# A change to a kernel

A Trainium2 kernel in raw Bass. Each change is traced through the code before it is run; then its result is given, and at the end why.

## The inputs

From the reference program:

~~~python
D_MODEL = 1024
BATCH = 1
SEQ = 512
DEPTH = 1
EPS = 1e-6
NEG = -1e30
A_HEADS = 8
A_KV_HEADS = 2
A_HEAD_DIM = 64
WINDOW = 128
BLOCK = 128
N_BUCKETS = 32
MAX_DISTANCE = 128
B_HEADS = 8
Q_LORA = 384
KV_LORA = 256
NOPE_DIM = 64
ROPE_DIM = 32
V_DIM = 64
ROPE_THETA = 10000.0
A_WIDTH = A_HEADS * A_HEAD_DIM
B_WIDTH = B_HEADS * V_DIM
MIX_WIDTH = A_WIDTH + B_WIDTH
IN_SPLITS = (A_WIDTH, A_KV_HEADS * A_HEAD_DIM, A_KV_HEADS * A_HEAD_DIM, Q_LORA, KV_LORA, ROPE_DIM)
IN_WIDTH = sum(IN_SPLITS)
N_EXPERTS = 16
EXPERT_FF = 1024
CAPACITY_FACTOR = 2
GRID_W = 64
CTX_LEN = 256
N_MIXERS = 2
A_HEADS_2 = 4
A_DK = 128
A_DV = 256
N_DIR = 2
CHUNK = 64
D_FF = 2816
A_PROJ = 2 * A_HEADS_2 * A_DK + A_HEADS_2 * A_DV + D_MODEL + 2 * N_DIR * A_HEADS_2
N_A = sum(1 for i in range(DEPTH) if i % N_MIXERS == 0)
N_B = DEPTH - N_A
_drawn_inputs = setup_inputs
def setup_inputs(seed=0):
    out = dict(first_inputs(seed))
    for name, value in second_inputs(seed + 1).items():
        if name != "x":
            out[name + "_2"] = value
    return out
def setup_inputs(seed=0):
    import zlib
    import numpy as np
    out = dict(_drawn_inputs(seed))
    spreads = {}
    factors = {'a_sink': 8.0,
     'b_mod_2': 3.183,
     'g_mix_2': 3.853,
     'g_ffn_2': 5.35,
     'a_head_gain_2': 8.0,
     'f_b_conv_2': 8.0}
    for name, (base, spread) in spreads.items():
        noise = np.random.default_rng([zlib.crc32(name.encode()), seed]).standard_normal(out[name].shape)
        drawn = base * np.exp(spread * noise) if base else spread * noise
        out[name] = __import__('jax').numpy.asarray(drawn.astype(out[name].dtype))
    for name, factor in factors.items():
        out[name] = (out[name] * factor).astype(out[name].dtype)
    return out
~~~

## The kernel

This version passes the check below. Parts that the changes do not touch are left out, as marked.

~~~python
from contextlib import ExitStack
import math
import numpy as np
import concourse.bass as bass
from concourse import mybir
F32 = mybir.dt.float32
F32R = mybir.dt.float32r
ALU = mybir.AluOpType
ACT = mybir.ActivationFunctionType
AX = mybir.AxisListType
P = 128
S = 512
D = 1024
NT = S // P
KD = D // P
# ... lines 16 to 22 left out
NEXP, CAP, PAIRS = 16, 64, 8
# ... lines 24 to 27 left out
CTXN = 256
# ... lines 29 to 33 left out
SLOT = 2048
RINGN = 16
NCHUNK = 24 * PAIRS
# ... lines 37 to 45 left out
SHARED = {
# ... lines 47 to 51 left out
    "pe_moe": "x_pe_posb x_pe_g x_pe_xe x_pe_xT x_pe_aT x_pe_sc x_used pe_cx pe_pgc",
    "act_moe": "x_sil x_aT x_xe_a x_xT_a x_ye_a x_yhi cx_hh cx_wh cxe wg_hi gpc",
    "dve_moe": "x_selcur x_onehot x_GT x_xe_d x_xT_d x_gcol x_act x_ye_d x_ylo x_add cx_hl cx_wl wg_lo",
# ... lines 55 to 90 left out
    def inc(self, name, key=0, by=1):
        shared = SEM_OF.get(name, name)
        self.count[shared] = self.count.get(shared, 0) + by
        self.here[name, key] = self.count[shared]
        return self.sem(name), by
    def at(self, name, key=0):
        return self.sem(name), self.value(name, key)
# ... lines 98 to 123 left out
def program(nc, I, out, known):
# ... lines 125 to 129 left out
    with ctx:
        M = Marks(nc, ctx, known)
        inc, at = M.inc, M.at
        base = -(-nc.sbuf_base // 32) * 32
        SB = ctx.enter_context(nc.sbuf_tensor("sb", [P, WORDS], F32))
        def place(name, off, n, dtype):
            return nc.alloc_sbuf_tensor_at(name, [P, n], dtype, offset=base + 4 * off)
        R_LOW = place("r_low", 0, 12288, F32R)
        R_MID = place("r_mid", 12288, 12288, F32R)
        R_TOP = place("r_top", T16, 9728, F32R)
        R_ACT = place("r_act", QKV + 3072, 5120, F32R)
        R_H = place("r_h", QKV, 6144, F32R)
        RAW = place("raw", 0, 12288, F32)
        CONV = place("conv", SPARE, 3 * S, F32)
# ... lines 144 to 152 left out
        def view(v, *shape):
            return v.rearrange("p (a b) -> p a b", a=shape[0])
# ... lines 155 to 181 left out
        wg = view(place("gate_weights", where[0], KD * 16, F32)[:, :], KD)
# ... lines 183 to 195 left out
        R_MOD = place("r_mod", MODROW, 3 * HALF, F32R)
        assert where[0] <= T16, where[0] - T16
        hot, outside, bvec = modrow[:, 0, :], modrow[:, 1, :], modrow[:, 2, :]
        w_in, w_in_lo, w_in_hi = (view(v[:, 0:KD * 1440], KD) for v in (RAW, R_LOW, R_MID))
        w_qb = sb(W_QB, 3, 768)
        w_kvb = sb(W_KVB, 2, 1024)
        w_o = view(place("raw_o", W_O, KD * D, F32)[:, :], KD)
        w_mod = [sb(o, 3072) for o in (0, 3072, 6144, W_O, W_O + 3072)]
        x_res = sb(XR, NT, D)
        xT_hi = [place(f"r_xhi{k}", T16 + k * S, S, F32R) for k in range(KD)]
        xT_lo = [place(f"r_xlo{k}", QKV + k * S, S, F32R) for k in range(KD)]
# ... lines 207 to 209 left out
        zr = sb(Z + NT * QKW, NT, ZR)
        cqT = sb(Z, 5, S)
        qTa = sb(QKV, 4, S)
        kz = sb(QKV + 2048, 2, S)
        bias = sb(QKV + 4096, AH, 384)
        pA = sb(XR, 8, 384)
        ptA = sb(T16 + 2048, 4, 384)
        oT = view(place("x_ot", T16, KD * S, F32)[:, :], KD)
        wo_hi, wo_lo = view(R_LOW[:, 0:KD * D], KD), view(R_MID[:, 4096:4096 + KD * D], KD)
        oT_hi = [R_LOW[:, 8192 + k * S:8192 + (k + 1) * S] for k in range(4)] \
            + [place(f"r_oh{k}", o, S, F32R)[:, :] for k, o in enumerate((Z + 4096, Z + 4608, Z + 5120, SPARE))]
        oT_lo = [R_TOP[:, k * S:(k + 1) * S] for k in range(KD)]
        qb = sb(QKV, NT, 768)
        kb = sb(QKV + 3072, NT, 768)
        vb = sb(QKV + 6144, NT, 512)
        pB = [sb(o, S) for o in (SPARE, SPARE + S, SPARE + 2 * S, Z + 4096)]
        pT = [[sb(XR + 2048 * g + 1024 * e, NT, 256) for e in range(2)] for g in range(2)]
        sqB = [sb(XR + 2560, 1280), sb(XR + 1024, 1280)]
        rope_t = sb(XR, 4 * 128)
        qkT_hi, qkT_lo = ([[place(f"r_{part}{j}{h}", o + 1024 * n + 512 * j, S, F32R)[0:BW, :] for j in range(2)]
                           for h, o in enumerate((Z, Z + 2048, RING + 6 * SLOT, RING + 7 * SLOT))] for n, part in enumerate(("bh", "bl")))
        sqA = sb(9216, 2, 4, P)
        sumO = sb(10240, 2, S)
        sqG = sb(11264, 2, 256)
        rO = mxA[:, 0:8]
        h2 = sb(Z, NT, D)
        h2T = sb(QKV + 4096, 2, KD, P)
        g2row = sb(QKV + 6144, D)
        junk2 = sb(SPARE + 512, D)
        lpart = [sb(SPARE + 1536 + P * i, P) for i in range(2)]
        lsel = max8.rearrange("p a b -> p (a b)")
        wr_g = csil
        rows16 = sb(Z + 4096, 2, S)
        scan16, work = rows16[0:16, 0, :], rows16[0:16, 1, :]
        sel = sb(SPARE, S)[0:16, :]
# ... lines 245 to 251 stand in the diff
        def ring_before(c):
# ... lines 253 to 260 stand in the diff
        selcur = place("r_selcur", SELCUR, P, F32R)[0:16, :]
        h2hi = [place(f"r_h2hi{t}", QKV + t * D, D, F32R) for t in range(NT)]
        h2lo = [place(f"r_h2lo{t}", Z + t * D, D, F32R) for t in range(NT)]
        xeT = sb(Z + 4096, 2, KD, CAP)
        YEHI, YE = QKV + 4096, QKV + 5120
        yehi = place("r_yehi", YEHI, D, F32R)
        yelo = place("r_yelo", YE, D, F32R)
        ye = sb(YE, D)
        xe = place("x_rows", YEHI, D, F32)
        actT = [sb(Z + 4096, 4, P), sb(Z + 5120, 4, P)]
        GT = place("r_gt", SPARE, S, F32R)
        sil = act = sb(SPARE + 512, S)
        onehot = view(place("r_onehot", SPARE + 1024, NT * P, F32R)[:, :], NT)
        MDX = MDV + 1
        vm = sb(12288, 6 * MH, MDX).rearrange("p (t h) c -> p t h c", h=MH)
        kTm = sb(18456, MH, S)
        qTm = sb(20504, MH, S)
        kr = sb(MODROW, MH, NT, MDK)
        krc = sb(SPARE, NCT, MH * MDK)
        xc = [sb(SLOT_AT[6], D), sb(SLOT_AT[6] + D, D)]
        hcT = sb(SLOT_AT[7], KD, CTXN)
        vc = sb(YE, NCT, HALF)
        w_vc = sb(SLOT_AT[0], KD, HALF)
        xn = sb(8192, NT, D)
        Mn = sb(QKV + 7168, S)[0:36, :]
        Mn_hi = place("r_mnh", QKV + 6144, S, F32R)[0:36, :]
        Mn_lo = place("r_mnl", QKV + 6656, S, F32R)[0:36, :]
        ident_r = place("r_id", QKV + 7680, 40, F32R)[0:36, :]
        refs = sb(QKV + 7936, 7, 36)[0:36, :, :]
        gates = sb(Z, 5, ALLN)
        osig = sb(Z, NT, D)
        xs = sb(T16, NT, D)
        ym = sb(T16, NT, D)
        decay = [sb(QKV + 4096, 2, S), sb(QKV, 2, S)]
        qs = [sb(QKV + 5120, 2, S), sb(QKV + 1024, 2, S)]
        kp = [sb(o, 2 * 5, MDK).rearrange("p (d t) c -> p d t c", d=2) for o in (Z + 4096, QKV + 2048)]
# ... lines 297 to 312 left out
        conv = view(CONV[:, :], 3, S)
# ... lines 314 to 325 left out
        def proj_end(n):
            kind, j = PROJ[n]
            if kind in "vo":
                return ("pe_" + kind, (j // 2, 5 if kind == "v" else 3)) if j % 2 else ("pe_" + kind + "h", j // 2)
            return ("pe_" + kind + "l", 2 * j + 1)
        hT_hi = [R_H[:, k * S:(k + 1) * S] for k in range(KD)]
        hT_lo, hT_x = ([place(f"r_h{n}{k}", T16 + k * S, S, dt)[:, :] for k in range(KD)] for n, dt in (("l", F32R), ("x", F32)))
        wg_both = view(R_MID[:, 15624 - 12288:15624 - 12288 + 256], KD)
# ... lines 334 to 342 left out
        PIECES = [("up", j) for j in range(6)] + [("down", j) for j in range(3)] \
# ... lines 344 to 355 left out
        hF_lo, hF_x = ([place(f"r_f{n}{k}", (QKV + 3072 + k * S, Z + 4096 + (k - 2) * S, MODROW + (k - 5) * S)[(k >= 2) + (k >= 5)],
# ... lines 357 to 371 left out
        def _(pe):
# ... lines 373 to 454 left out
            def a_scores(b):
                n, g = divmod(b, 2)
                lo, hi = keys(n)
                for i in range(4):
# ... lines 459 to 461 left out
                    pe.matmul(bank(x, (hi - lo + 1) * P), qTa[r, h // 2, n * P:(n + 1) * P],
                              kz[r, g, lo * P:(hi + 1) * P], start=True, stop=True).then_inc(*inc("pe_As", (b, i)))
# ... lines 464 to 477 left out
            for b in range(8):
                n, g = divmod(b, 2)
                lo, hi = keys(n)
                nk = hi - lo + 1
# ... lines 482 to 492 left out
                for i0 in (0, 2):
                    for i in (i0, i0 + 1):
                        pe.wait_ge(*at("ptA_" + "da"[i % 2], (b, i)))
                    for kk in range(nk):
                        for i in (i0, i0 + 1):
                            o = PS[64 * (i % 2):64 * (i % 2) + 64, x * HALF + (i // 2) * P:x * HALF + (i // 2 + 1) * P]
                            mm = pe.matmul(o, zr[:, lo + kk, g * AD:(g + 1) * AD], ptA[:, i, kk * P:(kk + 1) * P],
# ... lines 500 to 722 left out
                claim(3, ("x_aT", (i, e)))
                pe.wait_ge(*at("x_act", (i, e)))
                for fb in range(4):
                    tr = pe.transpose(bank(3)[:, fb * P:(fb + 1) * P], act[:, fb:512:4], ident)
                tr.then_inc(*inc("x_pe_aT", (i, e)))
            def scatter(i, n):
                t, hf = divmod(n, 2)
                if n == 0:
                    pe.wait_ge(*at("x_GT", i))
                if n < 2:
                    pe.wait_ge(*at("x_yhi", (i, n)))
                    pe.wait_ge(*at("x_ylo", (i, n)))
                b = claim(scatter_bank(i, n), ("x_add", (i, n)))
                pe.matmul(bank(b), GT[:, t * P:(t + 1) * P], yehi[:, hf * HALF:(hf + 1) * HALF], start=True, stop=False)
                pe.matmul(bank(b), GT[:, t * P:(t + 1) * P], yelo[:, hf * HALF:(hf + 1) * HALF],
                          start=False, stop=True).then_inc(*inc("x_pe_sc", (i, n)))
            def weights(i, n, b, lhsT, adds=None):
                for ch in range(4):
                    c = 24 * i + 4 * n + ch
                    if c % 2 == 0:
                        pe.wait_ge(*at(f"w_slot{ring_slot(c) // 2}", c))
                    for kk in range(2):
                        k = 2 * ch + kk
                        if c == NCHUNK - 1:
                            pe.wait_ge(*at(f"w_last{kk}"))
                        for hf in range(2):
                            mm = pe.matmul(PS[64 * hf:64 * hf + 64, b * HALF:(b + 1) * HALF], lhsT(k),
                                           ring[ring_slot(c)][:, kk, hf * HALF:(hf + 1) * HALF],
                                           start=(k == 0), stop=(k == KD - 1), skip_group_check=True)
                    mm.then_inc(*inc("x_used", c))
                    if adds is not None and i and ch == 1:
                        for m in range(adds, adds + 4):
                            scatter(i - 1, m)
            def context_product(p):
                for tt in range(NCT):
                    claim(6 + tt, ("cxe", (p, tt)))
# ... lines 759 to 765 stand in the diff
                        mm = split_product(bank(6 + tt, 256), hc_hi[:, o:o + P], hc_lo[:, o:o + P], w_h[:, k, :], w_l[:, k, :],
                                           k == 0, k == KD - 1)
                mm.then_inc(*inc("pe_cx", p))
            def context_gates():
                bank_of["pgc"] = claim(5, ("gpc", 0))
                pe.wait_ge(*at("wg_lo"))
                for n_, h in enumerate((hc_hi, hc_lo)):
                    for k in range(KD):
                        mm = pe.matmul(PS[0:32, 5 * HALF:5 * HALF + CTXN], wg_both[:, k, :], h[:, k * CTXN:(k + 1) * CTXN],
                                       start=(n_ == 0 and k == 0), stop=(n_ == 1 and k == KD - 1))
                mm.then_inc(*inc("pe_pgc"))
            def tokens(e):
                return lambda k: xeT[:, e, k, :]
            def hidden(e):
                return lambda k: actT[e][:, k % 4, CAP * (k // 4):CAP * (k // 4) + CAP]
            gather(0)
            turn_xe(0)
            for i in range(PAIRS):
                pe.wait_ge(*at("x_xT_d", i))
                pe.wait_ge(*at("x_xT_a", i))
                weights(i, 0, claim(0, ("x_sil", (i, 0))), tokens(0))
                weights(i, 1, claim(1, ("x_act", (i, 0))), tokens(0), adds=0)
                if i >= CX_FROM:
                    context_product(i - CX_FROM)
                weights(i, 2, claim(2, ("x_sil", (i, 1))), tokens(1), adds=4)
                turn_act(i, 0)
                claim(4, ("x_GT", i))
                pe.wait_ge(*at("x_selcur", i))
                pe.matmul(bank(4), selcur, posr, start=True, stop=True).then_inc(*inc("x_pe_posb", i))
                weights(i, 3, claim(0, ("x_act", (i, 1))), tokens(1))
                if i + 1 < PAIRS:
                    gather(i + 1)
                else:
                    context_gates()
                pe.wait_ge(*at("x_aT", (i, 0)))
# ... lines 801 to 815 left out
            def gate_parts(hi, lo, n, name):
                x = nb("p" + name, ("gp" + name[1], 0))
                for n_, h in enumerate((hi, lo)):
# ... lines 819 to 837 left out
            def first_keys():
                w_h, w_l = view(p_hi(0), KD), view(p_lo(0), KD)
                for h in range(2):
                    nb(("kl", h), ("kl", h))
                for k in range(KD):
                    pe.wait_ge(*at("hT_h", k))
                    for h in range(2):
                        x, c = bank_of["kl", h], slice(h * P, (h + 1) * P)
                        pe.matmul(bank(x), w_h[:, k, c], hT_hi[k], start=(k == 0), stop=False, skip_group_check=True)
                        pe.matmul(bank(x), w_l[:, k, c], hT_hi[k], start=False, stop=False, skip_group_check=True)
                for k in range(KD):
                    pe.wait_ge(*at(("hT_l", "hT_m")[k % 2], k))
                    for h in range(2):
                        mm = pe.matmul(bank(bank_of["kl", h]), w_h[:, k, h * P:(h + 1) * P], hT_lo[k], start=False, stop=(k == KD - 1),
# ... lines 852 to 913 left out
            def wide_product(kind, j, tt, rows, t, parts):
# ... lines 915 to 917 left out
                hi, lo, c = rows[0], rows[1], slice(t * P, (t + 1) * P)
                for part in parts:
                    n = PROJ.index((kind, j // 2 * 2 + part))
                    w_h, w_l = view(p_hi(n), 4), view(p_lo(n), 4)
                    for k in range(4):
                        mm = split_product(bank(bank_of[key]), hi[4 * part + k][:, c], lo[4 * part + k][:, c], w_h[:, k, :], w_l[:, k, :],
# ... lines 924 to 928 left out
            for m_, (kind, j) in enumerate(PROJ):
                pe.wait_ge(*(at("plo", m_) if m_ else at("plo0")))
                w_h, w_l = view(p_hi(m_), KD), view(p_lo(m_), KD)
# ... lines 932 to 948 left out
                elif kind in "kq":
                    hi, lo, n = lat
                    for h in (2 * j, 2 * j + 1):
                        c = slice(h % 2 * P, (h % 2 + 1) * P)
                        x = nb((kind + "l", h), (kind + "l", h))
                        for k in range(KD):
                            mm = split_product(bank(x, n), w_h[:, k, c], w_l[:, k, c], hi[k], lo[k], k == 0, k == KD - 1)
# ... lines 956 to 987 left out
            def first_half(part, ks, ts):
                w_h = view(wo2_hi[0], KD)
                for k in ks:
                    pe.wait_ge(*at("w2hi", (0, k // 4)))
                    pe.wait_ge(*at("yT_" + part, k))
                    for t in ts:
                        x = bank_of["w2", 0, t]
                        pe.matmul(bank(x), (yT_hi if part == "h" else yT_lo)[k][:, t * P:(t + 1) * P], w_h[:, k, :],
# ... lines 996 to 1021 left out
            w_l = view(wo2_lo[0], KD)
            pe.wait_ge(*at("w2lo", (0, 1)))
            for t in range(NT):
                x, c = bank_of["w2", 0, t], slice(t * P, (t + 1) * P)
                for k in range(KD):
                    mm = pe.matmul(bank(x), yT_hi[k][:, c], w_l[:, k, :], start=False, stop=(k == KD - 1), skip_group_check=True)
# ... lines 1028 to 1038 left out
            for hf in (1,):
                pe.wait_ge(*at("w2lo", (hf, 1)))
                w_h, w_l = view(wo2_hi[hf], KD), view(wo2_lo[hf], KD)
                for t in range(NT):
# ... lines 1043 to 1045 left out
                    for k in range(KD):
                        c = slice(t * P, (t + 1) * P)
                        mm = split_product(bank(x), yT_hi[k][:, c], yT_lo[k][:, c], w_h[:, k, :], w_l[:, k, :], k == 0, k == KD - 1)
                    mm.then_inc(*inc("pe_w2", (hf, t)))
            def first_up(f, i, a):
                hi, lo = view(w_hi(0), KD), view(w_lo(0), KD)
# ... lines 1052 to 1056 left out
                for k in range(KD):
                    pe.wait_ge(*at("hh", (a, k)))
                    pe.matmul(o, hi[:, k, c], hF_hi[k][:, cols], start=(k == 0), stop=False)
                    pe.matmul(o, lo[:, k, c], hF_hi[k][:, cols], start=False, stop=False)
# ... lines 1061 to 1065 left out
            def down(q, t, hfs=(0, 1)):
                j = PIECES[q][1]
                hi, lo = view(w_hi(q), 4), view(w_lo(q), 4)
                for hf in hfs:
# ... lines 1070 to 1073 left out
                    for f in fs:
                        if t == 0 and hf == 0:
                            pe.wait_ge(*at("gl_lo", f))
                        mm = split_product(bank(x), g_hi(f)[:, t * P:(t + 1) * P], g_lo(f)[:, t * P:(t + 1) * P],
                                           hi[:, f % 4, hf * HALF:(hf + 1) * HALF], lo[:, f % 4, hf * HALF:(hf + 1) * HALF],
                                           f == GROUP * (j // 3), f in (GROUP - 1, NF - 1))
                    mm.then_inc(*inc("pe_dn", (j, t, hf)))
            for q, (kind, j) in enumerate(PIECES):
# ... lines 1082 to 1089 left out
                elif kind == "up":
                    hi, lo = view(w_hi(q), KD), view(w_lo(q), KD)
                    for f in (2 * j, 2 * j + 1):
                        for i, freed in enumerate(("cv", "gm")):
                            x = nb((("gate", "val")[i], f), (freed, f))
                            c = slice(256 * i + (f % 2) * P, 256 * i + (f % 2 + 1) * P)
                            for k in range(KD):
                                mm = split_product(bank(x), hi[:, k, c], lo[:, k, c], hF_hi[k], hF_lo[k], k == 0, k == KD - 1)
# ... lines 1098 to 1108 left out
        def rotate(eng, buf, x1, x2, tabs, shape, name, key):
# ... lines 1110 to 1115 left out
            eng.tensor_tensor(x1, tt[0], tt[1], ALU.subtract)
            return eng.tensor_tensor(x2, tt[2], tt[3], ALU.add)
        @block.scalar
        def _(eng):
            act_ = nc.scalar.activation
            def copy(o, i_, scale=1.0, bias=0.0):
                return act_(o, i_, ACT.Identity, bias=bias, scale=scale)
# ... lines 1123 to 1357 left out
                eng.wait_ge(*at("rs2e", t))
                act_(rs[:, 4 + t:5 + t], rs[:, 4 + t:5 + t], ACT.Sqrt).then_inc(*inc("rs2s", t))
                if t > 1:
                    parts_evac((0, 3)[t - 2])
                if t in (1, 2):
                    h2_round(t - 1)
                if t == 0:
                    eng.wait_ge(*at("xc_in"))
                    for tt in range(NCT):
                        if tt:
                            eng.wait_ge(*at("ssqc", tt - 1))
                        act_(sb(SLOT_AT[7], D), xc[tt], ACT.Square, accum_out=ssq[:, 12 + tt:13 + tt]).then_inc(*inc("ssqc", tt))
                if t == 1:
                    eng.wait_ge(*at("rsc"))
                    for tt in range(NCT):
                        copy(xc[tt], xc[tt], scale=rs[:, 12 + tt:13 + tt]).then_inc(*inc("xc", tt))
            eng.wait_ge(*at("lgm"))
            act_(tmp64, tmp64, ACT.Exp).then_inc(*inc("lge"))
            context_cols(range(2))
            eng.wait_ge(*at("pe_affT"))
            copy(work, PS[0:16, bank_of["affT"] * HALF:(bank_of["affT"] + 1) * HALF]).then_inc(*inc("affT"))
            context_cols(range(2, KD))
            h2_round(3)
            for tt in range(NCT):
                eng.wait_ge(*at("pe_vc", tt))
                copy(vc[:, tt, :], bank(bank_of["vc", tt])).then_inc(*inc("vc", tt))
            def x_rows(i):
                eng.wait_ge(*at("x_pe_xe", (i, 1)))
                copy(xe[:, HALF:D], bank(7)).then_inc(*inc("x_xe_a", i))
            def x_cols(i):
                eng.wait_ge(*at("x_pe_xT", (i, 1)))
                copy(xeT[:, :, 4:8, :].rearrange("p e k c -> p k e c"), bank(7).rearrange("p (k e c) -> p k e c", k=4, e=2)).then_inc(*inc("x_xT_a", i))
            def y_rows(i, e):
                eng.wait_ge(*at("x_used", 24 * i + 16 + 4 * e + 3))
                b = 1 + e
                if i == 0 and e == 0:
# ... lines 1394 to 1403 stand in the diff
                    if p < 2:
                        a = copy(krc_first[:, tt, 256 * p:256 * p + 256], bank(6 + tt, 256), scale=MDK ** -0.5)
                    else:
                        a = copy(vm[:, tt, p, 0:MDV], bank(6 + tt, 256))
                    a.then_inc(*inc("cxe", (p, tt)))
            x_rows(0)
            x_cols(0)
            for i in range(PAIRS):
                if i == CX_FROM:
                    eng.wait_ge(*at("hc_in"))
                    copy(hc_hi[:, :], hc_x[:, :]).then_inc(*inc("cx_hh"))
                if i >= CX_FROM:
                    context_round(i - CX_FROM)
                if i == PAIRS - 1:
                    eng.wait_ge(*at("wg_in"))
                    copy(wg_hi, wg).then_inc(*inc("wg_hi"))
                for e in range(2):
                    eng.wait_ge(*at("x_used", 24 * i + 8 * e + 3))
                    if i or e:
                        eng.wait_ge(*at("x_pe_aT", (i, 0) if e else (i - 1, 1)))
                    act_(sil, bank(2 * e), ACT.Silu).then_inc(*inc("x_sil", (i, e)))
                    if i >= CX_FROM and e == 0:
                        context_rows(i - CX_FROM)
                eng.wait_ge(*at("x_pe_aT", (i, 0)))
                copy(actT[0], bank(3).rearrange("p (k q) -> p k q", k=4)).then_inc(*inc("x_aT", (i, 0)))
                if i == PAIRS - 1:
                    eng.wait_ge(*at("pe_pgc"))
                    copy(gpart["gc"], bank(5, CTXN)[0:32, :]).then_inc(*inc("gpc"))
                if i + 1 < PAIRS:
                    x_rows(i + 1)
                eng.wait_ge(*at("x_pe_aT", (i, 1)))
                copy(actT[1], bank(3).rearrange("p (k q) -> p k q", k=4)).then_inc(*inc("x_aT", (i, 1)))
                y_rows(i, 0)
                if i + 1 < PAIRS:
                    x_cols(i + 1)
# ... lines 1439 to 1447 left out
            def round_proj(n):
                eng.wait_ge(*at(f"proj{n % 3}", n))
                if n >= 3:
                    eng.wait_ge(*at(*proj_end(n - 3)))
# ... lines 1452 to 1668 left out
        def _(eng):
# ... lines 1670 to 1677 left out
            def x_rest(half, ks):
                for k in ks:
                    eng.wait_ge(*at("xT_h", (half, k | 1)))
                    c = slice(half * 256, (half + 1) * 256)
                    ve.scalar_tensor_tensor(xT_lo[k][:, c], bank(4 * half + k // 2)[:, (k % 2) * 256:(k % 2 + 1) * 256],
                                            col1[:, C_LN1 + k:C_LN1 + k + 1], xT_hi[k][:, c].bitcast(F32),
                                            ALU.mult, ALU.subtract).then_inc(*inc("xT_l", (half, k)))
            def w_rest(k):
                eng.wait_ge(*at("wi_h", k))
                ve.tensor_tensor(w_in_lo[:, k, :], w_in[:, k, :], w_in_hi[:, k, :].bitcast(F32), ALU.subtract).then_inc(*inc("wi_l", k))
# ... lines 1688 to 1742 left out
            def a_soft1(b):
                n, g = divmod(b, 2)
                lo = max(0, n - 1) - (n - 1)
# ... lines 1746 to 1748 left out
                for i in range(4):
                    x = 4 * b + i
                    eng.wait_ge(*at("pe_As", (b, i)))
                    ve.tensor_tensor_reduce(pA[:, 4 * (b % 2) + i, 0:w], bank(bank_of["As", b, i], w),
                                            bias[:, 4 * g + i, lo * P:lo * P + w], 1.0, -3.0e38, ALU.add, ALU.max,
# ... lines 1754 to 1846 left out
            def b_rest(h):
                for j, (name, col) in enumerate((("q", qcolB[0:BW, :]), ("k", col2[0:BW, C_BKN:C_BKN + 1]))):
                    eng.wait_ge(*at(name + "h", h))
                    x = bank_of["bT", h, j]
                    ve.scalar_tensor_tensor(qkT_lo[h % 4][j], PS[0:BW, x * HALF:(x + 1) * HALF], col,
                                            qkT_hi[h % 4][j].bitcast(F32), ALU.mult, ALU.subtract).then_inc(*inc(name + "l_b", h))
# ... lines 1853 to 1855 left out
            def o_rest(k):
                eng.wait_ge(*at("oTh", k))
                ve.tensor_tensor(oT_lo[k], oT[:, k, :], oT_hi[k].bitcast(F32), ALU.subtract).then_inc(*inc("oTl", k))
            def wo_rest(k):
                eng.wait_ge(*at("woh", k))
                ve.tensor_tensor(wo_lo[:, k, :], w_o[:, k, :], wo_hi[:, k, :].bitcast(F32), ALU.subtract).then_inc(*inc("wol", k))
# ... lines 1862 to 1870 left out
            mean_eps(rO[:, 0:4], bank(bank_of["on", 0], 4), HALF).then_inc(*inc("rO1", 0))
# ... lines 1872 to 1912 left out
            def h2_rest(t):
                eng.wait_ge(*at("h2hi", t))
                ve.tensor_tensor(h2lo[t][:, :], h2[:, t, :], h2hi[t][:, :].bitcast(F32), ALU.subtract).then_inc(*inc("h2lo", t))
# ... lines 1916 to 1962 left out
            ve.tensor_tensor(tmp64, tmp64, sm4[:, 0:4].unsqueeze(2).broadcast_to([P, NT, 16]), ALU.subtract).then_inc(*inc("lgm"))
# ... lines 1964 to 1985 left out
            def choose(i):
                if i:
                    eng.wait_ge(*at("x_pe_posb", i - 1))
                    eng.wait_ge(*at("x_pe_g", i - 1))
                for e in range(2):
                    a = ve.tensor_tensor(onehot[:, :, e * CAP:(e + 1) * CAP],
                                         posT[:, :, 2 * i + e:2 * i + e + 1].broadcast_to([P, NT, CAP]),
                                         slot_row.unsqueeze(1).broadcast_to([P, NT, CAP]), ALU.is_equal)
                a.then_inc(*inc("x_onehot", i))
                ve.tensor_copy(selcur.rearrange("p (e c) -> p e c", e=2),
                               ident[0:16, 2 * i:2 * i + 2].unsqueeze(2).broadcast_to([16, 2, CAP])).then_inc(*inc("x_selcur", i))
            def x_rows(i):
                eng.wait_ge(*at("x_pe_xe", (i, 0)))
                ve.tensor_copy(xe[:, 0:HALF], bank(6)).then_inc(*inc("x_xe_d", i))
                eng.wait_ge(*at("x_pe_g", i))
                for e in range(2):
                    a = ve.tensor_copy(gcol[64 * e:64 * e + 64, i % 2:i % 2 + 1],
                                       PS[64 * e:64 * e + 64, 5 * HALF + 2 * i + e:5 * HALF + 2 * i + e + 1])
                a.then_inc(*inc("x_gcol", i))
            def x_cols(i):
                eng.wait_ge(*at("x_pe_xT", (i, 0)))
                ve.tensor_copy(xeT[:, :, 0:4, :].rearrange("p e k c -> p k e c"), bank(6).rearrange("p (k e c) -> p k e c", k=4, e=2)).then_inc(*inc("x_xT_d", i))
            def act_rows(i, e):
                eng.wait_ge(*at("x_used", 24 * i + 8 * e + 7))
                eng.wait_ge(*at("x_sil", (i, e)))
                ve.tensor_tensor(act, sil, bank((1, 0)[e]), ALU.mult).then_inc(*inc("x_act", (i, e)))
            def y_rows(i, e):
                eng.wait_ge(*at("x_used", 24 * i + 16 + 4 * e + 3))
                b = 1 + e
                if i == 0 and e == 0:
                    eng.wait_ge(*at("vc_out"))
                ve.tensor_copy(ye[64 * e:64 * e + 64, HALF:D], PS[64:P, b * HALF:(b + 1) * HALF]).then_inc(*inc("x_ye_d", (i, e)))
            def add_rows(i, n):
                t, hf = divmod(n, 2)
                o = x_res[:, t, hf * HALF:(hf + 1) * HALF]
                eng.wait_ge(*at("x_pe_sc", (i, n)))
# ... lines 2022 to 2028 stand in the diff
            x_cols(0)
            for i in range(PAIRS):
                if i == CX_FROM:
                    eng.wait_ge(*at("cx_hh"))
                    ve.tensor_tensor(hc_lo[:, :], hc_x[:, :], hc_hi[:, :].bitcast(F32), ALU.subtract).then_inc(*inc("cx_hl"))
                if i >= CX_FROM:
                    context_rest(i - CX_FROM)
                for n in range(4):
                    if i:
                        add_rows(i - 1, n)
                act_rows(i, 0)
                if i == PAIRS - 1:
                    eng.wait_ge(*at("wg_hi"))
                    ve.tensor_tensor(wg_lo, wg, wg_hi.bitcast(F32), ALU.subtract).then_inc(*inc("wg_lo"))
                for n in range(4, 8):
                    if i:
                        add_rows(i - 1, n)
                eng.wait_ge(*at("x_pe_posb", i))
                ve.tensor_scalar(GT[:, :], bank(4), slot_col, None, ALU.is_equal).then_inc(*inc("x_GT", i))
                if i + 1 < PAIRS:
                    choose(i + 1)
                act_rows(i, 1)
                if i + 1 < PAIRS:
                    x_rows(i + 1)
                y_rows(i, 0)
                if i + 1 < PAIRS:
                    x_cols(i + 1)
                y_rows(i, 1)
                for hf in range(2):
                    s_ = slice(hf * HALF, (hf + 1) * HALF)
                    eng.wait_ge(*at("x_yhi", (i, hf)))
                    ve.scalar_tensor_tensor(yelo[:, s_], ye[:, s_], gcol[:, i % 2:i % 2 + 1], yehi[:, s_].bitcast(F32),
                                            ALU.mult, ALU.subtract).then_inc(*inc("x_ylo", (i, hf)))
            def rest_of_wg():
                ve.memset(gsel, 0.0).then_inc(*inc("gsel0"))
                eng.wait_ge(*at("gsel0"))
# ... lines 2065 to 2077 left out
            def rest_of_proj(n):
                eng.wait_ge(*at("phi", n))
                ve.tensor_tensor(p_lo(n), p_raw(n), p_hi(n).bitcast(F32), ALU.subtract).then_inc(*inc("plo", n))
# ... lines 2081 to 2094 left out
            def h_rest(k):
                eng.wait_ge(*at("hT_h", k))
                ve.tensor_tensor(hT_lo[k], hT_x[k], hT_hi[k].bitcast(F32), ALU.subtract).then_inc(*inc("hT_m", k))
# ... lines 2098 to 2106 left out
            def add_gate_bias(name, lo, n):
                eng.wait_ge(*at("pe_" + name))
                x = bank_of[name] * HALF
                for q in range(4):
                    d = q % 2
                    src = PS[32 * q:32 * q + 4, x:x + n]
                    dst = gates[32 * d:32 * d + 4, q // 2, lo:lo + n]
# ... lines 2114 to 2121 left out
            def m_scans():
                eng.wait_ge(*at("gln"))
                ve.scalar_tensor_tensor(LF, LF, 0.0, TM, ALU.min, ALU.subtract).then_inc(*inc("lf"))
# ... lines 2125 to 2128 left out
                ve.tensor_tensor(CC, IT, BC, ALU.subtract).then_inc(*inc("cc"))
# ... lines 2130 to 2133 left out
            def m_rows():
                ends = TM[:, CTXN - 1:ALLN - P:P]
                steps = esA[0:36, 0:3]
                ve.tensor_tensor(steps, ends[:, 0:3], ends[:, 1:4], ALU.subtract).then_inc(*inc("Gr"))
# ... lines 2138 to 2144 left out
                ve.tensor_scalar(gates[fwd, 0, 0:CTXN], gates[fwd, 4, 0:CTXN], gates[fwd, 2, CTXN - 1:CTXN], None, ALU.subtract)
                ve.tensor_scalar(gates[bwd, 0, 0:CTXN], gates[bwd, 4, 0:CTXN][:, ::-1], gates[bwd, 2, CTXN - 1:CTXN], None, ALU.subtract)
                for i in range(3):
                    lo, end, back = CTXN + i * P, CTXN + (i + 1) * P - 1, CTXN + (NT - 1 - i) * P
                    ve.tensor_scalar(gates[fwd, 0, lo:lo + P], gates[fwd, 4, lo:lo + P], gates[fwd, 2, end:end + 1], None, ALU.subtract)
                    ve.tensor_scalar(gates[bwd, 0, back:back + P], gates[bwd, 4, lo:lo + P][:, ::-1], gates[bwd, 2, end:end + 1], None, ALU.subtract)
# ... lines 2151 to 2155 left out
            def m_exponents(h):
# ... lines 2157 to 2160 left out
                for d in range(2):
                    eng.wait_ge(*at("bb", (h, d)))
                    ve.tensor_tensor(decay[h % 2][:, d, :].rearrange("p (n t) -> p n t", n=NT),
                                     ccol[:, :, d, h:h + 1].broadcast_to([P, NT, P]),
                                     bank(bank_of["mb", h, d]).rearrange("p (n t) -> p n t", n=NT), ALU.subtract).then_inc(*inc("dm", (h, d)))
# ... lines 2166 to 2178 left out
            for n, (kind, j) in enumerate(PROJ):
# ... lines 2180 to 2198 left out
                if (kind, j) == ("v", 3):
# ... lines 2200 to 2205 left out
                    ve.tensor_tensor(Mn_lo, Mn, Mn_hi.bitcast(F32), ALU.subtract).then_inc(*inc("cnl"))
# ... lines 2207 to 2241 left out
            def y_rest(k):
                eng.wait_ge(*at("yT_h", k))
                ve.scalar_tensor_tensor(yT_lo[k], bank(bank_of["yT", k]), col2[:, C_HG + k:C_HG + k + 1], yT_hi[k].bitcast(F32),
                                        ALU.mult, ALU.subtract).then_inc(*inc("yT_l", k))
# ... lines 2246 to 2271 left out
            def rest_of_w2(i):
                for half in range(2):
                    c = slice(half * 2048, (half + 1) * 2048)
                    eng.wait_ge(*at("w2hi", (i, half)))
                    ve.tensor_tensor(wo2_lo[i][:, c], wo2_raw[i][:, c], wo2_hi[i][:, c].bitcast(F32), ALU.subtract).then_inc(*inc("w2lo", (i, half)))
# ... lines 2277 to 2292 left out
            def rest_of_piece(q):
                for half in range(2):
# ... lines 2295 to 2298 left out
                    ve.tensor_tensor(w_lo(q, o, 2048), w_raw(q, o, 2048), w_hi(q, o, 2048).bitcast(F32), ALU.subtract).then_inc(*inc("wlo", (q, half)))
# ... lines 2300 to 2314 left out
            def f_cols(a):
# ... lines 2316 to 2321 left out
                for k in range(1, KD, 2):
                    eng.wait_ge(*at("hh", (a, k)))
                    ve.tensor_tensor(hF_lo[k][:, cols], hF_x[k][:, cols], hF_hi[k][:, cols].bitcast(F32), ALU.subtract).then_inc(*inc("hm", (a, k)))
# ... lines 2325 to 2375 left out
        def _(eng):
# ... lines 2377 to 2411 left out
            eng.wait_ge(*at("x_used", NCHUNK - 1))
            eng.wait_ge(*at("phi", 0))
            eng.tensor_tensor(p_lo(0), p_raw(0), p_hi(0).bitcast(F32), ALU.subtract).then_inc(*inc("plo0"))
            for k in range(0, KD, 2):
                eng.wait_ge(*at("hT_h", k))
                eng.tensor_tensor(hT_lo[k], hT_x[k], hT_hi[k].bitcast(F32), ALU.subtract).then_inc(*inc("hT_l", k))
# ... lines 2418 to 2457 left out
            for a in range(2):
                cols = slice(256 * a, 256 * a + 256)
                for k in range(0, KD, 2):
                    eng.wait_ge(*at("hh", (a, k)))
                    eng.tensor_tensor(hF_lo[k][:, cols], hF_x[k][:, cols], hF_hi[k][:, cols].bitcast(F32), ALU.subtract).then_inc(*inc("hl", (a, k)))
            for f in range(NF):
                eng.wait_ge(*at("gh", f))
                eng.tensor_tensor(g_lo(f), conv[:, f % 3, :], g_hi(f).bitcast(F32), ALU.subtract).then_inc(*inc("gl_lo", f))
        @block.sync
        def _(sp):
# ... lines 2468 to 2493 left out
            def expert_load(c, halves=None):
# ... lines 2495 to 2497 left out
                if RINGN <= c < 2 * RINGN or c == NCHUNK - 2:
                    for i in range(2):
                        sp.wait_ge(*at("x_used", ring_before(c + i)))
                        if c == NCHUNK - 2 and i == 1:
                            for kk in range(2):
                                sp.dma_start(sb(RING_AT[s + 1] + kk * D, D), rows[:, SLOT + kk * D:SLOT + (kk + 1) * D]).then_inc(*inc(f"w_last{kk}", 0, 16))
                        else:
                            sp.dma_start(sb(RING_AT[s + i], SLOT), rows[:, i * SLOT:(i + 1) * SLOT]).then_inc(*inc(f"w_slot{s // 2}", c, 16))
                    return
                if c >= RINGN:
                    sp.wait_ge(*at("x_used", ring_before(c + 1)))
                if halves is None and RING_AT[s + 1] == RING_AT[s] + SLOT:
                    sp.dma_start(sb(RING_AT[s], 2 * SLOT), rows).then_inc(*inc(f"w_slot{s // 2}", c, 16))
                else:
                    for i in halves or (0, 1):
                        sp.dma_start(sb(RING_AT[s + i], SLOT), rows[:, i * SLOT:(i + 1) * SLOT]).then_inc(*inc(f"w_slot{s // 2}", c, 16))
            sp.wait_ge(*at("pe_Bo", 7))
            sp.dma_start(x_res, xv).then_inc(*inc("x_again", 0, 16))
            sp.dma_start(g2row, I["ln2_g"].broadcast_to([P, D])).then_inc(*inc("g2_in", 0, 16))
            for r, j4, i in GATE_AT:
                sp.dma_start(bmrow[32 * j4:32 * j4 + 1, r - 1, :], I["b_mod_2"][:, (4 * r + j4) * HALF:(4 * r + j4 + 1) * HALF]).then_inc(*inc("bmod_in", 0, 16))
            sp.wait_ge(*at("pe_on", 1))
            expert_load(10, (1,))
            for t in range(NCT):
                sp.dma_start(xc[t], I["ctx_2"][0, t * P:(t + 1) * P, :]).then_inc(*inc("xc_in", 0, 16))
            aw = I["a_w_in_2"].rearrange("a (k p) n -> p (a k) n", p=P)
            sp.wait_ge(*at("pe_wo", (3, 0, 1)))
            sp.dma_start(w_vc, aw[:, :, 1024:1024 + HALF]).then_inc(*inc("w_vc", 0, 16))
            sp.dma_start(wg, I["a_w_in_2"].rearrange("a (k p) n -> p (a k) n", p=P)[:, :, 3072:3088]).then_inc(*inc("wg_in", 0, 16))
            expert_load(14)
            expert_load(10, (0,))
            expert_load(2, (0,))
            sp.wait_ge(*at("gate_row"))
            for r, j4, i in GATE_AT:
                sp.dma_start(gate_dram[i // 2:i // 2 + 1, (i % 2) * HALF:(i % 2 + 1) * HALF], modrow[32 * j4:32 * j4 + 1, r, :]).then_inc(*inc("gate_out", 0, 16))
            sp.wait_ge(*at("pe_wo", (3, 1, 1)))
            expert_load(0)
            expert_load(2, (1,))
            expert_load(8)
            sp.wait_ge(*at("gate_out"))
            sp.wait_ge(*at("pe_lp", NT - 1))
            sp.wait_ge(*at("h2", (NT - 1, 1)))
            expert_load(4)
            sp.wait_ge(*at("pe_hcT", KD // 2 - 1))
            expert_load(12, (0,))
            sp.wait_ge(*at("pe_vc", "half"))
            expert_load(6, (0,))
            sp.wait_ge(*at("pe_vc", NCT - 1))
            expert_load(6, (1,))
            sp.wait_ge(*at("hc_out"))
# ... lines 2548 to 2554 stand in the diff
                    sp.wait_ge(*at("x_used", SWITCH - 3))
                    sp.dma_start(hc_x[:, :], hc_dram).then_inc(*inc("hc_in", 0, 16))
# ... lines 2557 to 2564 stand in the diff
            freed = {8: proj_end(11), 9: ("pe_w2", (0, 3)), 10: ("pe_w2", (1, 3))}
            for q in range(3, len(PIECES)):
                freed[8 + q] = piece_end(q - 3)
            def piece(n):
                dst = view(w_raw(n - 8), KD)
                if n in freed:
                    sp.wait_ge(*at(*freed[n]))
                if PIECES[n - 8][0] == "up":
                    lo = PIECES[n - 8][1] * 256
                    sp.dma_start(dst[:, :, 0:256], uw[:, :, lo:lo + 256]).then_inc(*inc(f"big{n % 3}", n, 16))
                    sp.dma_start(dst[:, :, 256:512], uw[:, :, FF + lo:FF + lo + 256]).then_inc(*inc(f"big{n % 3}", n, 16))
                else:
                    f0 = 4 * PIECES[n - 8][1]
                    nf = min(4, NF - f0)
                    sp.dma_start(view(w_raw(n - 8), 4)[:, 0:nf, :], dwn[:, f0:f0 + nf, :]).then_inc(*inc(f"big{n % 3}", n, 16))
            dwn = I["f_w_down_2"].rearrange("a (f p) n -> p (a f) n", p=P)
            for n, (kind, j) in enumerate(PROJ):
                if n == 3:
                    sp.wait_ge(*at("x_pe_sc", (PAIRS - 1, 7)))
                    sp.dma_start(krc, krc_first.rearrange("p t c -> p (t c)").rearrange("p (t c) -> p t c", t=NCT)).then_inc(*inc("krc_in", 0, 16))
                sp.wait_ge(*(at(*proj_end(n - 3)) if n >= 3 else at("pe_cx", 3)))
                if n == 3:
                    for t in range(NCT):
                        sp.dma_start(vm[:, t, 0:2, 0:MDV], vc_dram[:, t * HALF:(t + 1) * HALF].rearrange("p (h c) -> p h c", h=2)).then_inc(*inc("vc_in", 0, 16))
                if kind in "kq":
                    lo = {"k": 512, "q": 0}[kind] + 256 * j
                    rows = view(p_raw(n), KD), aw[:, :, lo:lo + 256]
                else:
                    lo = {"v": 1024, "o": 2048}[kind] + HALF * (j // 2)
                    rows = view(p_raw(n), 4), aw[:, j % 2 * 4:j % 2 * 4 + 4, lo:lo + HALF]
                sp.dma_start(*rows).then_inc(*inc(f"proj{n % 3}", n, 16))
            sp.wait_ge(*at(*proj_end(11)))
            for i in range(2):
                sp.dma_start(view(wo2_raw[i], KD), ow[:, :, i * HALF:(i + 1) * HALF]).then_inc(*inc(f"w2_in{i}", 0, 16))
            sp.wait_ge(*at("pe_Mo", (MH - 1, NT - 1, 1)))
            piece(8)
            sp.wait_ge(*at("gate_out"))
            for g in range(2):
                sp.dma_start(ga_b[:, g, :], gate_dram[g:g + 1, :].broadcast_to([P, D])).then_inc(*inc("ga_in", 0, 16))
            sp.dma_start(gfin, I["g_final_2"].rearrange("(a n) -> a n", a=1).broadcast_to([P, D])).then_inc(*inc("gfin_in", 0, 16))
            for n in range(9, 8 + len(PIECES)):
                piece(n)
            ov = out.rearrange("a (t p) d -> p (a t) d", p=P)
            for t in range(NT):
                sp.wait_ge(*at("fin", t))
                if t < NT - 1:
                    sp.wait_ge(*at("fin_a", t))
                lo = HALF if t == NT - 1 else 0
                sp.dma_start(ov[:, t, lo:D], x_res[:, t, lo:D]).then_inc(*inc("out", 0, 16))
            sp.wait_ge(*at("out"))
            sp.wait_ge(*at("out_a"))
        return M.result()
_INS = ["x", "rel_bias", "ln1_g", "w_in", "a_q_norm_g", "a_k_norm_g", "a_sink", "cq_norm_g", "w_qb", "ckv_norm_g",
        "w_kvb", "b_qn_g", "b_qr_g", "b_kn_g", "b_kr_g", "out_a_g", "out_b_g", "w_o", "ln2_g", "w_router", "w_gate",
        "w_up", "w_down", "c_2", "ctx_2", "c_ctx_2", "w_mod_2", "b_mod_2", "g_mix_2", "g_ffn_2", "a_w_in_2",
        "a_b_gate_2", "a_head_gain_2", "a_w_out_2", "f_w_up_2", "f_w_conv_2", "f_b_conv_2", "f_w_down_2", "g_final_2"]
def kernel(**inputs):
    import concourse.bacc as bacc
    from concourse.bass_utils import run_bass_kernel_spmd
    arrays = {f"in_{n}": np.ascontiguousarray(inputs[n]) for n in _INS}
# ... lines 2625 to 2633 left out
~~~

## The check

Each version is built for the chip and then run in the instruction-level simulator with its race detector on. The run must end, and the outputs must be finite and agree with the reference within bounds. A version can fail by a data race, a semaphore race, a deadlock, NaN or inf, wrong values, a read of memory that it has not written, or a refusal by the build. The simulator fills memory that was never written with NaN and refuses most reads of bytes that still belong to an earlier tile.

## Change 1, to the kernel above

~~~diff
--- before.py
+++ after.py
@@ -245,7 +245,7 @@
         SLOT_AT = [RING + SLOT * n for n in range(12)] + [T16, T16 + SLOT]
         RING_AT = SLOT_AT[10:14] + [MODROW, QKV + 6144] + SLOT_AT[0:10]
         ring = [sb(o, 2, D) for o in RING_AT]
-        SWITCH, KEPT = 96, (0, 1, 2, 3, 4, 5, 14, 15)
+        SWITCH, KEPT = 96, (0, 1, 2, 3, 14, 15, 4, 5, 8, 9)
         CX_FROM = 4
         def ring_slot(c):
             return c % RINGN if c < SWITCH else KEPT[(c - SWITCH) % len(KEPT)]
@@ -253,8 +253,7 @@
             if c < SWITCH:
                 return c - RINGN
             return SWITCH - RINGN + ring_slot(c) if c < SWITCH + len(KEPT) else c - len(KEPT)
-        cx_raw, cx_lo, cx_hi = ([place(f"r_{n}{i}", o + SLOT * i, SLOT, dt) for i in range(2)]
-                                for n, o, dt in (("cxw", 0, F32), ("cxl", 0, F32R), ("cxh", 2 * SLOT, F32R)))
+        cx_raw, cx_lo, cx_hi = (place(f"r_{n}", o, SLOT, dt) for n, o, dt in (("cxw", 0, F32), ("cxl", 0, F32R), ("cxh", SLOT, F32R)))
         hc_hi, hc_x, hc_lo = (place(f"r_hc{n}", o, KD * CTXN, dt) for n, o, dt in (("h", 8192, F32R), ("x", 10240, F32), ("l", 10240, F32R)))
         krc_first = sb(14344, NCT, HALF)
         posr = place("r_posr", TABS, S, F32R)[0:16, :]
@@ -759,7 +758,7 @@
                 if p == 0:
                     pe.wait_ge(*at("cx_hl"))
                 pe.wait_ge(*at("cx_wl", p))
-                w_h, w_l = view(cx_hi[p % 2][:, :], KD), view(cx_lo[p % 2][:, :], KD)
+                w_h, w_l = view(cx_hi[:, :], KD), view(cx_lo[:, :], KD)
                 for tt in range(NCT):
                     for k in range(KD):
                         o = k * CTXN + tt * P
@@ -1394,10 +1393,10 @@
                     eng.wait_ge(*at("vc_out"))
                 copy(ye[64 * e:64 * e + 64, 0:HALF], PS[0:64, b * HALF:(b + 1) * HALF]).then_inc(*inc("x_ye_a", (i, e)))
             def context_round(p):
-                eng.wait_ge(*at(f"cx_in{p % 2}", p))
-                if p >= 2:
-                    eng.wait_ge(*at("pe_cx", p - 2))
-                copy(cx_hi[p % 2][:, :], cx_raw[p % 2][:, :]).then_inc(*inc("cx_wh", p))
+                eng.wait_ge(*at("cx_in", p))
+                if p:
+                    eng.wait_ge(*at("pe_cx", p - 1))
+                copy(cx_hi[:, :], cx_raw[:, :]).then_inc(*inc("cx_wh", p))
             def context_rows(p):
                 for tt in range(NCT):
                     eng.wait_ge(*at("pe_cx", p))
@@ -2022,7 +2021,7 @@
                 ve.tensor_tensor(o, o, bank(scatter_bank(i, n)), ALU.add).then_inc(*inc("x_add", (i, n)))
             def context_rest(p):
                 eng.wait_ge(*at("cx_wh", p))
-                ve.tensor_tensor(cx_lo[p % 2][:, :], cx_raw[p % 2][:, :], cx_hi[p % 2][:, :].bitcast(F32), ALU.subtract).then_inc(*inc("cx_wl", p))
+                ve.tensor_tensor(cx_lo[:, :], cx_raw[:, :], cx_hi[:, :].bitcast(F32), ALU.subtract).then_inc(*inc("cx_wl", p))
             choose(0)
             h2_rest(3)
             x_rows(0)
@@ -2548,7 +2547,7 @@
             expert_load(12, (1,))
             def context_load(p):
                 lo = (512, 768, 1536, 1792)[p]
-                sp.dma_start(view(cx_raw[p % 2][:, :], KD), aw[:, :, lo:lo + 256]).then_inc(*inc(f"cx_in{p % 2}", p, 16))
+                sp.dma_start(view(cx_raw[:, :], KD), aw[:, :, lo:lo + 256]).then_inc(*inc("cx_in", p, 16))
             for c in range(RINGN, NCHUNK, 2):
                 expert_load(c)
                 if c == 100:
@@ -2557,8 +2556,7 @@
                     context_load(0)
                 if c % 24 == 22 and c // 24 in (4, 5, 6):
                     p = c // 24 - 3
-                    if p >= 2:
-                        sp.wait_ge(*at("pe_cx", p - 2))
+                    sp.wait_ge(*at("pe_cx", p - 1))
                     context_load(p)
             ow = I["a_w_out_2"].rearrange("a (k p) n -> p (a k) n", p=P)
             uw = I["f_w_up_2"].rearrange("a (k p) n -> p (a k) n", p=P)
~~~

### Trace

1. Hunks in order.
 - `KEPT` grows from 8 to 10 ring indices: 14,15 move to third place and 8,9 are new.
 - `cx_raw`, `cx_lo`, `cx_hi` become single buffers at words 0, 0 and 2048 (each 2048 long). Before, they were pairs at 0/2048 and 4096/6144.
 - `context_product` reads the single buffers.
 - `context_round` waits on one semaphore `cx_in`, and on `pe_cx` of p-1 instead of p-2.
 - `context_rest` uses the single buffers.
 - `context_load` writes the single `cx_raw` and increments `cx_in` by 16.
 - Later context loads wait for `pe_cx` of p-1.

2. Ring arithmetic. `RING_AT = SLOT_AT[10:14] + [MODROW, QKV + 6144] + SLOT_AT[0:10]`, so indices 8,9 are SLOT_AT[2],[3], at RING+4096 to RING+8192. The line setting RING is left out.
 For c=96, 98, 100, 102, 104 the slots are 0,1; 2,3; 14,15; 4,5; 8,9. c=106 returns to 0,1.
 `ring_before` gives 80+slot for the first ten: c=104 waits for x_used 88 and 89, the last pre-switch users of slots 8,9. From 106 on it gives c-10: 106 waits on 97 through c+1=107, and 97 was in slot 1. Each reload therefore follows the use of its own slot.

3. The last chunks. (190-96)%10 = 4, so 190 is in slot 14 and 191 in slot 15, as before. The two `w_last` DMAs write `RING_AT[s + 1] + kk * D`, which is slot 15, and PE reads `ring[ring_slot(c)]` with c=191, also slot 15. The waits are x_used 180 and 181, the previous occupants. The ending chunks agree.

4. Could the early part deadlock? c=100 now needs x_used 95, since `ring_before(101)` is 80+15. Chunks through 95 are loaded before SP stops there, and 96 to 99 are already queued, so PE can reach 95 without later loads. `x_used` 93 is then already met and context load 0 follows. ACT needs `cx_in` only at i=4. This costs prefetch but makes no cycle.

5. Later context loads. At c=118, `expert_load` waits for x_used 109, chunk 13 of pair 4. `context_product(0)` stands after `weights(i, 1, ...)`, chunk 103, so pe_cx 0 precedes 109 on PE, and the new wait is met. At 142 the values are 133 and product 1, after 127; at 166 they are 157 and product 2, after 151. No cycle.

6. Does one context buffer lose data? Load p waits for pe_cx p-1. That product waited for cx_wl p-1, which waited for cx_wh p-1, so ACT's read of raw, DVE's in-place subtract and PE's reads have all finished. `copy(cx_hi[:, :], ...)` has its own wait on pe_cx p-1. The DVE in-place form reads and writes the same elements, as it did at address 0 before. The values hold.

7. Semaphores. `cx_in` rises 16, 32, 48, 64, and two loads are never in flight together, because load p follows the consumption of p-1. The Trainium skill's DMA page warns that two transfers in flight on one semaphore can fill each other's count; that case does not arise here. `w_slot4` resumes at c=104 after x_used 89, and PE had already waited on its earlier value. The counts are ordered.

8. Who else owns the words of slots 8,9? If RING is 0, they are words 4096 to 8191, exactly the words released by the second context copies. The printed layout agrees with RING=0: `hc_hi` at 8192 and `hc_x` at 10240 are slots 10 and 11, and `krc_first`, 14344 to 15367, lies mostly in slot 13, which the wait on x_used 93 covers. Slot 14 begins at 16384, just above `wg_both`, which ends at 15880. The new ring buffers do not touch the single context buffers or `hc`.

9. Question: does anything treat the old context area as free once the context products end? After the expert loop SP runs `sp.wait_ge(*(at(*proj_end(n - 3)) if n >= 3 else at("pe_cx", 3)))` and then loads `p_raw(n)`. For n=0, 1, 2 the only wait is pe_cx 3. A piece is 8*256 or 4*512, so 2048 words, and three may be loaded before any is consumed (`proj{n % 3}`, `proj_end(n - 3)`). The definition of `p_raw` is left out.

10. Where can three such pieces lie so that pe_cx 3 suffices in the passing version? Old kept slots 0 to 5, 14 and 15 are busy until chunk 191. Words 8192 to 12287 hold `hc_hi` and `hc_lo`, which `context_gates` reads after `weights(i, 3, ...)`, later than pe_cx 3. Words 12288 to 15367 hold `vm` context rows and `krc_first`. QKV and Z soon hold `hT_hi` and `gates`. That leaves the old context area, 0 to 8191, the very area pe_cx protects. Three pieces take 6144 words, and only 4096 lie below word 4096. At least one piece then falls on 4096 to 8191, unless an unseen spare place exists.

11. Timing at the end. Pair 7 is chunks 168 to 191. The last loads are 182 in slots 4,5; 184 in 8,9; 186 in 0,1; 188 in 2,3; 190 in 14,15. Chunks 184 and 185 are n=4, ch 0 and 1, read by PE from slots 8 and 9.
 SP's last ring wait is x_used 181; then pe_cx 3 is already met (its product precedes chunk 176). So the three `p_raw` loads issue after 181, while PE still has 184 and 185 to read. No printed wait in those loads names x_used 185.
 Queue order on SP does not help: the DMA page says a later transfer is not ordered behind an earlier one, and PE's reads are not ordered by it anyway.

12. Could another wait rescue this? For n=3 there is a wait on `x_pe_sc` of (7, 7), but n=0, 1, 2 are issued before it. The gpsimd wait on `x_used` of `NCHUNK - 1` protects `p_lo(0)`, not the raw loads. In the passing version the raw loads were safe because nothing in 0 to 8191 was a ring slot after 96; the change removes that.

13. Weighing. Ring indices, context handshakes, semaphores and deadlock all close. What remains is the projection load into words that now hold chunks 184 and 185, guarded only by pe_cx 3. RING and `p_raw` are unseen, so the overlap rests on the layout that the printed addresses leave. The forecast is an unordered DMA write against PE weight reads (or the still-arriving slot load), reported as a data race before wrong values would be compared.

Verdict before the run: it fails with a data race (chance of passing: 29 in 100).

### Result

The version failed with a data race.

~~~text
RaceCondition: Single-core race (core 0)
WRITE(raw_54) without proper synchronization with prior op WRITE(sb) that updates w_slot4 to 256, but this WRITE only waited on w_slot4 >= 240. Both are SDMA packets (numbered per (queue, engine) ring, over the whole run, in the order their producers registered them): prior is packets on HWDGE queue of SP (qSPDynamicHW) engines 0,1,2,3,4,5,6,7,8,9,10,11,12,13,14,15 (#170 on engine 0); current is packets on HWDGE queue of SP (qSPDynamicHW) engines 0,1,2,3,4,5,6,7,8,9,10,11,12,13,14,15 (#178 on engine 0): same ring (engine 0), but no packet from #170 up to (not including) #178 carries DMB or WB, [cut]
Prior Instruction I-11433 :  SP DMACopy wait:S[pe_moe]>=292 out=[dt.float32@sb_set+4096:[[53190, 128], [1, 4096]]] in=[dt.float32@in_w_down_set+14680064:[[4096, 128], [1, 4096]]] queue=qSPDynamicHW mode=Copy oob_is_err=True cce_op=AluOpType.bypass single_packet=False ant_dge_precooked=True  update:S[w_slot4]+=16
Current Instruction I-11448 :  SP DMACopy wait:S[pe_moe]>=293 out=[dt.float32@raw_54_set+4096:[[12288, 128], [256, 8], [1, 256]]] in=[dt.float32@in_a_w_in_2_set:[[3088, 128], [395264, 8], [1, 256]]] queue=qSPDynamicHW mode=Copy oob_is_err=True cce_op=AluOpType.bypass single_packet=False ant_dge_precooked=True  update:S[proj2]+=16
~~~

## Trying a fix

Step 11 found it. The message puts chunk 184's `sb+4096` load (`w_slot4` to 256, slots 8 and 9) against `raw_54+4096`, load n=2 (`proj2`), whose `pe_moe>=293` is pe_cx 3. That load needs `x_used` 185. Only n=2 is named; n=0 and 1 likely lie below word 4096.

~~~diff
--- before.py
+++ after.py
@@ -2582,4 +2582,6 @@
                     sp.dma_start(krc, krc_first.rearrange("p t c -> p (t c)").rearrange("p (t c) -> p t c", t=NCT)).then_inc(*inc("krc_in", 0, 16))
                 sp.wait_ge(*(at(*proj_end(n - 3)) if n >= 3 else at("pe_cx", 3)))
+                if n == 2:
+                    sp.wait_ge(*at("x_used", NCHUNK - 7))
                 if n == 3:
                     for t in range(NCT):
~~~

NCHUNK - 7 is 185, the last chunk in slots 8 and 9. PE waits for `w_slot4` before 184, so this wait orders both the slot load and the weight reads before n=2. All ring loads are already issued, so no cycle arises. The left-out `p_hi` and `p_lo` may also touch these words, but ACT and DVE likely reach them after their waits on `x_used` 191. An unseen writer is the main risk. Chance of passing: 86 in 100.

The patched version passed the check.

The run passed, which bears out the wait, though the patched version was not run on a chip. It cures the fault and keeps the whole change. "That load needs `x_used` 185" is too strong: the piece, words 4096 to 6143, lies in index 8, so chunk 184's use would order it; the wait holds back `p_raw(2)` one chunk more. Where `p_hi`, `p_lo` and the first two pieces lie remains a guess at left-out lines.

## Why change 1 failed

The rule is the DMA page's of the Trainium skill: a completion wait orders a later write after an earlier one, a shared queue does not. In the passing kernel ring indices 8 and 9 were last used by chunks 88 and 89. These words then held the `cx_hi` pair, which `pe_cx` 3 released. A chip could be harmed: PE could read projection weights as expert weights, or the late chunk could overwrite them.

The trace in hindsight. The forecast was right. Steps 9 and 11 decided it.

Step 2, "c=104 waits for x_used 88 and 89": the code waits on `ring_before(c + 1)`, 89, alone. Step 8, "exactly the words released by the second context copies": 4096 to 8191 held both `cx_hi` copies; the second copies stood at 2048 and 6144. Step 8, "lies mostly in slot 13": 14344 to 15367 lies wholly in `SLOT_AT[7]`, ring index 13, words 14336 to 16383. Step 10, "are busy until chunk 191": with the old `KEPT`, index 0 was last used by chunk 184 and only index 15 by 191; all eight were still in use at `pe_cx` 3, so the step's conclusion stands. Step 13, "words that now hold chunks 184 and 185": the reported piece covers 4096 to 6143, chunk 184 alone.

Steps 8 to 10 inferred RING=0 and the place of `p_raw` from printed addresses, the lines that set them being left out; the message settles the overlap, with index 8 at word 4096. It names the slot load, step 13's parenthesis, rather than the PE read.

To carry over. When a ring keeps slots longer over memory that another phase reuses, list every later load into those words and check that some wait orders it after the last use of the ring chunk there, since the end of the former owner no longer does.
